# Two-layer transformer: gated FFNs, windowed or sparse self-attention, cross-attention, layer norm

A Trainium2 kernel in raw Bass, and a series of changes to it. Each change is traced through the code, then its result is given.

The kernel runs a list of stages (FFN up and out in parts of 8, 7 and 7 chunks, key/value projection, attention, output projection), and every engine follows that list, or the slab list `chunks` made from it, in its own instruction stream. Weight slabs pass through four slots: a DMA loads `w_raw`, the scalar engine rounds it into `w_hi`, another engine subtracts to give `w_lo`, and PE multiplies high and low pieces into PSUM and posts `slab_done`. In an up stage the scalar engine writes `gated`, the vector engine writes `hidden`, and `hi` and `lo` split `hidden` into `h_hi` and `h_lo`, with two buffers and two bank pairs in alternation. In attention, scores, row maxima, exps, transposes and value products form a pipeline over units. Only semaphores order the engines; the parts of one FFN share their up and out semaphores, so their counts run on from part to part.

## The inputs

The reference program's inputs, by name, type and shape:

~~~text
x: float32 [1, 512, 1024]
mem: float32 [1, 256, 1024]
ln_g: float32 [2, 4, 1024]
ln_b: float32 [2, 4, 1024]
ffn1_w_gate: float32 [2, 1024, 2816]
ffn1_w_up: float32 [2, 1024, 2816]
ffn1_w_down: float32 [2, 2816, 1024]
ffn2_w_gate: float32 [2, 1024, 2816]
ffn2_w_up: float32 [2, 1024, 2816]
ffn2_w_down: float32 [2, 2816, 1024]
xattn_w_q: float32 [2, 1024, 1024]
xattn_w_kv: float32 [2, 1024, 2048]
xattn_w_o: float32 [2, 1024, 1024]
swa_w_in: float32 [1, 1024, 1536]
swa_sinks: float32 [1, 16]
swa_w_out: float32 [1, 1024, 1024]
nsa_w_in: float32 [1, 1024, 1840]
nsa_cmp_pos: float32 [1, 2, 32, 64]
nsa_cmp_w1: float32 [1, 2, 32, 64, 64]
nsa_cmp_w2: float32 [1, 2, 64, 64]
nsa_w_out: float32 [1, 1024, 1024]
gla_w_in: float32 [0, 1024, 3088]
gla_w_gate2: float32 [0, 16, 512]
gla_b_gate: float32 [0, 512]
gla_norm_g: float32 [0, 256]
gla_w_out: float32 [0, 1024, 1024]
pool_w: float32 [0, 4, 256, 256]
pool_scale: float32 [0, 1024]
~~~

## The kernel

This version passes the check below. Parts that the changes do not touch are left out, as marked.

~~~python
from contextlib import ExitStack
from types import SimpleNamespace
import numpy as np
import concourse.bass as bass
from concourse import mybir
ALU = mybir.AluOpType
ACT = mybir.ActivationFunctionType
AX = mybir.AxisListType
F32 = mybir.dt.float32
F32R = mybir.dt.float32r
I32 = mybir.dt.int32
P = 128
D = 1024
KC = D // P
SEQ = 512
NT = SEQ // P
MEM = 256
MT = MEM // P
DEPTH = 2
HEADS = 16
FFN = 2816
FPARTS = (8, 7, 7)
NCMP = SEQ // 16 - 1
CL = 32
EPS = 1e-5
ALPHA = (2 * DEPTH) ** 0.25
MASKED = -1.0e34
SLOTS = 4
SLAB = KC * P
NLN = 4 * DEPTH
assert sum(FPARTS) * P == FFN
def head_pairs(kind):
    if kind == "swa":
        return [(i, i + 4) if e == 0 else (8 + i, 12 + i) for i in range(4) for e in range(2)]
    return [(c, c + 8) for c in range(8)]
def plan():
    stages, chunks = [], []
    def stage(kind, sizes, **more):
        stages.append(SimpleNamespace(kind=kind, s0=len(chunks), n=len(sizes), **more))
        chunks.extend(sizes)
    ln = 0
    def ffn(layer, which, ln):
        for part, nf in enumerate(FPARTS):
            h0 = sum(FPARTS[:part])
            stage("up", [KC] * (2 * nf), x=ln, part=part, nf=nf, h0=h0, w=(layer, which))
            stage("out", [nf] * KC, part=part, nf=nf, h0=h0, ln=ln, w=(layer, which),
                  first=part == 0, last=part == len(FPARTS) - 1, of="ffn")
    for layer in range(DEPTH):
        ffn(layer, 1, ln)
# ... lines 50 to 52 left out
        stage("att_" + kind, [KC] * KC, x=ln)
        stage("out", [KC] * KC, part=0, nf=KC, ln=ln, first=True, last=True, of=kind, w=(layer, 0))
        ln += 1
        stage("kv_x", [KC] * (2 * KC), x=ln, w=(layer, 0))
        stage("att_x", [KC] * KC, x=ln, w=(layer, 0))
        stage("out", [KC] * KC, part=0, nf=KC, ln=ln, first=True, last=True, of="x", w=(layer, 0))
        ln += 1
        ffn(layer, 2, ln)
        ln += 1
    return stages, chunks
def attention_units(kind):
    T = SimpleNamespace(kind=kind, units=[], groups=[], blocks=[])
    nblocks = 2 if kind == "x" else 4
    for b in range(nblocks):
        block = SimpleNamespace(b=b, first=len(T.units))
        for half in ((0,) if kind == "x" else (0, 1)):
            head = b if kind == "x" else 2 * b + half
            for br in (("cmp", "sel", "win") if kind == "nsa" else (kind,)):
# ... lines 71 to 78 left out
                for n, (i, keys) in enumerate(tiles):
                    if n == 0 or kind == "x":
                        T.groups.append(SimpleNamespace(g=len(T.groups), br=br, b=b, half=half, head=head,
                                                        first=len(T.units)))
                    g = T.groups[-1]
                    g.last = len(T.units)
                    T.units.append(SimpleNamespace(u=len(T.units), b=b, half=half, head=head, br=br, i=i,
                                                   keys=keys, g=g.g, first=n == 0, last=n == len(tiles) - 1))
        block.last = len(T.units) - 1
        block.groups = len(T.groups)
# ... lines 89 to 92 left out
def build(nc, io):
    stages, chunks = plan()
    total = len(chunks)
    with ExitStack() as ctx:
        def sb(name, shape, dt=F32):
            return ctx.enter_context(nc.sbuf_tensor(name, shape, dt))
        def sem(name):
            return ctx.enter_context(nc.semaphore(name))
# ... lines 101 to 154 left out
        rgate = small[:, 56:60]
        rowmax = small[:, 60:76]
        cmpmax = small[:, 76:80]
        bank = [ctx.enter_context(nc.psum_tensor(f"bank{i}", [P, 512], F32)) for i in range(8)]
        B_OT, B_PV, B_S, B_T, B_MU, B_VAR = 1, 2, 4, 6, 4, 5
# ... lines 160 to 177 left out
        for n, st in enumerate(stages):
            st.id = n
            if st.kind in ("up", "out") and st.part:
                st.sem = stages[n - 2].sem
                continue
# ... lines 183 to 186 left out
            elif st.kind.startswith("kv"):
                names = ("aevac", "devac", "memhi", "memlo", "gexp", "gadd", "gate", "blkk", "c1", "c1g", "c2", "c2e")
                if st.kind == "kv_x":
                    names = names[:2]
# ... lines 191 to 202 left out
        def prior(st, kind=None):
            return next(s for s in reversed(stages[:st.id]) if kind is None or s.kind == kind)
        block = ctx.enter_context(nc.Block())
        def raw_count(base, i):
            return 16 * (base // SLOTS + 1) + 16 * i
        @block.sync
        def _(sp):
            def load(base, i, src):
                if base >= SLOTS:
                    sp.wait_ge(lo_ready, base - SLOTS + 1 + SLOTS * i)
                slot = base % SLOTS
                sp.dma_start(w_raw[slot][:, 0:src.shape[-1]], src).then_inc(raw_landed[slot], 16)
            runs = []
            at = {7: 0, 8: 0}
            for s, n in enumerate(chunks):
                if s < SLOTS or s == SLOTS or runs[-1][2] != n:
                    runs.append([s, 0, n, at[n]])
                runs[-1][1] += 1
# ... lines 221 to 264 left out
            def split(base, i, n):
                slot = base % SLOTS
                pool.wait_ge(hi_ready, base + 1 + SLOTS * i)
                pool.tensor_tensor(w_lo[slot][:, 0:n * P], w_raw[slot][:, 0:n * P],
                                   w_hi[slot][:, 0:n * P].bitcast(F32), ALU.subtract).then_inc(lo_ready, 1)
# ... lines 270 to 278 left out
                for k in range(SLOTS * turns, count):
                    split(s + k, 0, n)
                s += count
        @block.scalar
        def _(act):
            def round_slab(base, i=0):
                if base >= total:
                    return
                slot = base % SLOTS
                act.wait_ge(raw_landed[slot], raw_count(base, i))
                if base >= SLOTS:
                    act.wait_ge(slab_done, base - SLOTS + 1 + SLOTS * i)
                act.activation(w_hi[slot][:], w_raw[slot][:], ACT.Copy).then_inc(hi_ready, 1)
            act.dma_start(x[:], io["x"]).then_inc(x_in, 16)
            act.dma_start(lng[:], io["ln_g"]).then_inc(consts_in, 16)
            act.dma_start(lnb[:], io["ln_b"]).then_inc(consts_in, 16)
            act.dma_start(sinks[:], io["sinks"]).then_inc(consts_in, 16)
            act.dma_start(mem_raw, io["mem"]).then_inc(mem_in, 16)
            act.wait_ge(x_in, 16)
            for k in range(KC):
                act.activation(x_hi[:, k, :], x[:, k, :], ACT.Copy).then_inc(x_hi0, 1)
            for s in range(SLOTS - 1):
                round_slab(s)
            def up(st):
                z = st.sem
                def gate(base, i, p, q):
                    round_slab(base + 3, i)
                    act.wait_ge(slab_done, base + 1 + SLOTS * i)
                    if st.part or q >= 2:
                        act.wait_ge(z.hidden, st.h0 + p - 1)
                    act.activation(gated[q % 2], bank[2 * (q % 2)][:], ACT.Silu).then_inc(z.gated, 1)
                    round_slab(base + 4, i)
                def hi(p, q):
                    act.wait_ge(z.hidden, st.h0 + p + 1)
                    act.activation(h_hi[:, bass.ds(p, 1), :].rearrange("p a t -> p (a t)"), hidden[q % 2],
                                   ACT.Copy).then_inc(z.hhi, 1)
                lead = 2 - st.nf % 2
                for p in range(lead):
                    gate(st.s0 + 2 * p, 0, p, p)
                    if p:
                        hi(p - 1, p - 1)
                with act.Fori(0, (st.nf - lead) // 2) as i:
                    for k in range(2):
                        q = lead + k
                        gate(st.s0 + 2 * q, i, q + 2 * i, q)
                        hi(q - 1 + 2 * i, q - 1)
                hi(st.nf - 1, st.nf - 1)
            def out(st):
                if st is final:
                    for k in range(3, KC):
                        round_slab(st.s0 + k)
                else:
                    with act.Fori(0, 2) as i:
                        for k in range(4):
                            round_slab(st.s0 + k + 3, i)
                if st.last:
                    norm(st)
# ... lines 336 to 350 left out
            def mem_split(st):
                z = st.sem
                act.wait_ge(mem_in, 16 * (memload[st.id] + 1))
                act.wait_ge(slab_done, st.s0)
                act.activation(mem_hi, mem_raw, ACT.Copy).then_inc(z.memhi, 1)
            def kv(st):
# ... lines 357 to 376 left out
                if st.kind == "kv_nsa":
# ... lines 378 to 383 left out
                    act.wait_ge(z.c2, 1)
                    act.activation(kcmpT, bank[6][:, 0:NCMP], ACT.Copy).then_inc(z.c2e, 1)
                    act.wait_ge(z.c2, 2)
                    for half in range(2):
                        act.activation(vcmp[:, 64 * half:64 * half + 64], bank[7 - 4 * half][0:NCMP, 0:64],
                                       ACT.Copy).then_inc(z.c2e, 1)
            def attention(st):
                z = st.sem
                kind = st.kind[4:]
                T = attention_units(kind)
                nslab = 2 if kind == "x" else 1
                slopes = slope_nsa if kind == "nsa" else slope_swa
                span = slice(0, 640) if kind == "nsa" else slice(640, 896)
                def q_evac(b, i):
                    for n in range(nslab):
                        c = nslab * b.b + n
                        round_slab(st.s0 + c + 3, i)
                        act.wait_ge(slab_done, st.s0 + c + 1 + SLOTS * i)
                        act.activation(qs[b.b % 2][:, n, :], bank[0][:], ACT.Copy,
                                       scale=1 / 16 if kind == "x" else 0.125).then_inc(z.q, 1)
                def bias(h, i):
                    if h >= 2:
                        last = max(u.u for u in T.units if u.head == h - 2)
                        act.wait_ge(z.add, last + 1 + T.n * i)
                    act.activation(biasb[h % 2][:, 0:span.stop - span.start], dist[:, span], ACT.Copy,
                                   scale=slopes[:, bass.ds(h + T.heads * i, 1)]).then_inc(z.bias, 1)
# ... lines 410 to 423 left out
                    src = bank[B_S + u.u % 2] if kind == "x" else sS[u.u % 2]
                    act.activation(prob[u.u % 2][:, 0:w], src[:, 0:w], ACT.Exp, bias=negm[:, slot:slot + 1],
                                   accum_out=sums[:, slot:slot + 1]).then_inc(z.p, 1)
                def sink(g, i):
                    h = T.groups[g].head
                    act.activation(sinkexp[:, 4 * (g % 4):4 * (g % 4) + 4], negm[:, 4 * (g % 4):4 * (g % 4) + 4],
                                   ACT.Exp, bias=sinks[:, bass.ds(h + T.heads * i, 1)]).then_inc(z.sink, 1)
                def probT_evac(u, i):
                    act.wait_ge(z.t, u.u + 1 + T.n * i)
                    if u.u >= 2:
                        act.wait_ge(z.pv, u.u - 1 + T.n * i)
                    if u.br == "cmp":
                        act.activation(probT[u.u % 2][0:NCMP, :], bank[B_T + u.u % 2][0:NCMP, :],
                                       ACT.Copy).then_inc(z.pt, 1)
                    else:
                        w = P * len(u.keys)
                        act.activation(probT[u.u % 2][:, 0:w], bank[B_T + u.u % 2][:, 0:w], ACT.Copy).then_inc(z.pt, 1)
                def out_hi(b, i):
                    for n in range(nslab):
                        c = nslab * b.b + n
                        act.wait_ge(z.ot, c + 1 + SLOTS * i)
                        act.activation(h_hi[:, bass.ds(c + SLOTS * i, 1), :].rearrange("p a t -> p (a t)"),
                                       bank[B_OT][:], ACT.Copy).then_inc(z.ohi, 1)
                if kind != "x":
                    act.wait_ge(dist_ready, 4)
                with act.Fori(0, SLOTS * 2 // (T.nb * nslab)) as i:
                    for t in range(T.n + 8):
                        for b in T.blocks:
                            if t == max(b.first - nslab, 0):
                                q_evac(b, i)
                        if kind != "x":
                            for h in range(T.heads):
                                first = min(u.u for u in T.units if u.head == h)
                                if t == max(first - 2, 0):
                                    bias(h, i)
                        if t < T.n:
                            softmax_exp(T.units[t], i)
                            if kind == "swa" and T.units[t].last:
                                sink(T.units[t].g, i)
                        if 1 <= t <= T.n:
                            probT_evac(T.units[t - 1], i)
                        for b in T.blocks:
                            if t == b.last + 6:
                                out_hi(b, i)
            for st in stages:
                if st.kind == "up":
                    up(st)
                elif st.kind == "out":
                    out(st)
                elif st.kind.startswith("kv"):
                    kv(st)
                else:
                    attention(st)
                if st.kind == "out" and st.of == "x" and st.w[0] + 1 < DEPTH:
                    act.dma_start(mem_raw, io["mem"]).then_inc(mem_in, 16)
        @block.vector
        def _(dve):
            dve.wait_ge(iota_done, 3)
            dve.tensor_copy(dist[:, 0:512], dist_i[:, 0:512]).then_inc(dist_f, 1)
            dve.tensor_scalar(dist[:, 512:640], dist_i[:, 512:640], 15.5, None, ALU.add).then_inc(dist_f, 1)
            dve.tensor_copy(dist[:, 640:896], dist_i[:, 640:896]).then_inc(dist_f, 1)
            dve.wait_ge(consts_in, 48)
            dve.wait_ge(x_in, 16)
            for k in range(KC):
                dve.wait_ge(x_hi0, k + 1)
                dve.tensor_tensor(x_lo[:, k, :], x[:, k, :], x_hi[:, k, :].bitcast(F32),
                                  ALU.subtract).then_inc(x_ready[0], 1)
            def up(st):
                z = st.sem
                def hid(base, i, p, q):
                    dve.wait_ge(z.gated, st.h0 + p + 1)
                    dve.wait_ge(slab_done, base + 2 + SLOTS * i)
                    if st.part or q >= 2:
                        dve.wait_ge(z.hhi, st.h0 + p - 1)
                        dve.wait_ge(z.hlo, st.h0 + p - 1)
                    dve.scalar_tensor_tensor(out=hidden[q % 2], in0=gated[q % 2], scalar=0.5,
                                             in1=bank[2 * (q % 2) + 1][:], op0=ALU.mult,
                                             op1=ALU.mult).then_inc(z.hidden, 1)
                def lo(p, q):
                    dve.wait_ge(z.hhi, st.h0 + p + 1)
                    dve.tensor_tensor(h_lo[:, bass.ds(p, 1), :].rearrange("p a t -> p (a t)"), hidden[q % 2],
                                      h_hi[:, bass.ds(p, 1), :].rearrange("p a t -> p (a t)").bitcast(F32),
                                      ALU.subtract).then_inc(z.hlo, 1)
                lead = 2 - st.nf % 2
                for p in range(lead):
                    hid(st.s0 + 2 * p, 0, p, p)
                    if p:
                        lo(p - 1, p - 1)
                with dve.Fori(0, (st.nf - lead) // 2) as i:
                    for k in range(2):
                        q = lead + k
                        hid(st.s0 + 2 * q, i, q + 2 * i, q)
                        lo(q - 1 + 2 * i, q - 1)
                lo(st.nf - 1, st.nf - 1)
            def out(st):
                z = st.sem
                dve.sem_inc(z.free, 2)
                if st.last:
                    dve.memset(ysum, 0.0).then_inc(ln.sum, 1)
                with dve.Fori(0, 2) as i:
                    for k in range(4):
                        j = k + 4 * i
                        xj = x[:, bass.ds(j, 1), :].rearrange("p a t -> p (a t)")
                        dve.wait_ge(slab_done, st.s0 + k + 1 + SLOTS * i)
                        if st.first:
                            dve.scalar_tensor_tensor(out=xj, in0=xj, scalar=ALPHA, in1=bank[k % 2][:],
                                                     op0=ALU.mult, op1=ALU.add).then_inc(z.free, 1)
                        else:
                            dve.tensor_tensor(xj, xj, bank[k % 2][:], ALU.add).then_inc(z.free, 1)
                        if st.last:
                            dve.wait_ge(z.free, (2 + KC) * st.part + 3 + j)
                            dve.wait_ge(ln.sum, (KC + 1) * st.ln + 1 + j)
                            dve.tensor_tensor(ysum, ysum, xj, ALU.add).then_inc(ln.sum, 1)
# ... lines 537 to 549 left out
                def lo(j):
                    dve.wait_ge(ln.xf, c0 + j + 1)
                    dve.tensor_tensor(x_lo[:, j, :], x[:, j, :], x_hi[:, j, :].bitcast(F32),
                                      ALU.subtract).then_inc(x_ready[st.ln + 1], 1)
# ... lines 554 to 592 left out
            def attention(st):
                z = st.sem
                kind = st.kind[4:]
                T = attention_units(kind)
                nslab = 2 if kind == "x" else 1
                links = [0]
                per_turn = {"swa": 2 * T.ng, "x": T.ng, "nsa": 0}[kind]
                if kind == "nsa":
                    per_turn = sum(6 if g.br == "cmp" else 3 for g in T.groups)
                def link(ins, i):
                    links[0] += 1
                    ins.then_inc(z.chain, 1)
                    dve.wait_ge(z.chain, links[0] + per_turn * i)
                def add(u, i):
                    dve.wait_ge(z.s, u.u + 1 + T.n * i)
                    slot = 4 * (u.g % 4) + (0 if kind == "x" else u.i)
                    src = bank[B_S + u.u % 2]
                    if kind == "x":
                        if u.u >= 4:
                            dve.wait_ge(z.p, u.u - 3 + T.n * i)
                        dve.reduce_max(rowmax[:, slot:slot + 1], src[:, 0:MEM], AX.X).then_inc(z.add, 1)
                        dve.wait_ge(z.add, u.u + 1 + T.n * i)
                        dve.tensor_scalar(negm[:, slot:slot + 1], rowmax[:, slot:slot + 1], -1.0, None,
                                          ALU.mult).then_inc(z.nm, 1)
                        return
                    dve.wait_ge(z.bias, u.head + 1 + T.heads * i)
                    if u.u >= 2:
                        dve.wait_ge(z.p, u.u - 1 + T.n * i)
                    bias = biasb[u.head % 2]
                    if u.br == "cmp":
                        def blocks(t):
                            return t.rearrange("p (i n) -> p i n", i=NT)[:, :, 0:NCMP]
                        s3 = blocks(sS[u.u % 2][:, 0:P])
                        m = cmpmax
                        link(dve.tensor_tensor(s3, blocks(src[:, 0:P]), blocks(bias[:, 512:640]), ALU.add), i)
                        link(dve.tensor_reduce(m, s3, AX.X, ALU.max), i)
                        link(dve.tensor_scalar(m, m, -1.0e29, None, ALU.max), i)
                        dve.tensor_tensor(s3, s3, m[:, :, None].to_broadcast([P, NT, NCMP]),
                                          ALU.subtract).then_inc(z.nm, 1)
                        dve.sem_inc(z.add, 1)
                        return
                    w = P * len(u.keys)
                    b0 = (SEQ if kind == "nsa" else 256) - w
                    dve.sem_inc(cleared, 1)
                    dve.tensor_tensor_reduce(sS[u.u % 2][:, 0:w], src[:, 0:w], bias[:, b0:b0 + w], 1.0, -3.0e38,
                                             ALU.add, ALU.max, rowmax[:, slot:slot + 1]).then_inc(z.add, 1)
                    dve.wait_ge(z.add, u.u + 1 + T.n * i)
                    if kind == "swa":
                        dve.tensor_scalar(negm[:, slot:slot + 1], rowmax[:, slot:slot + 1],
                                          sinks[:, bass.ds(u.head + T.heads * i, 1)], -1.0,
                                          ALU.max, ALU.mult).then_inc(z.nm, 1)
                    else:
                        dve.tensor_scalar(negm[:, slot:slot + 1], rowmax[:, slot:slot + 1], -1.0, None,
                                          ALU.mult).then_inc(z.nm, 1)
                def cmp_sum(u, i):
                    dve.wait_ge(z.p, u.u + 1 + T.n * i)
                    slot = 4 * (u.g % 4)
                    p3 = prob[u.u % 2][:, 0:P].rearrange("p (i n) -> p i n", i=NT)
                    dve.tensor_reduce(sums[:, slot:slot + 4], p3[:, :, 0:NCMP], AX.X, ALU.add).then_inc(z.csum, 1)
                def finish(g, i):
                    slot = 4 * (g.g % 4)
                    src = bank[B_PV + g.g % 2]
                    dve.wait_ge(z.p, g.last + 1 + T.n * i)
                    if kind == "x":
                        u = T.units[g.first]
                        r = rinv[:, g.g % 2:g.g % 2 + 1]
                        if g.g >= 2:
                            dve.wait_ge(z.fin, g.g - 1 + T.ng * i)
                        link(dve.reciprocal(r, sums[:, slot:slot + 1]), i)
                        dve.wait_ge(z.pv, u.u + 1 + T.n * i)
                        if u.first and g.b >= 2:
                            dve.wait_ge(z.ot, 2 * (g.b - 1) + SLOTS * i)
                        dst = otok[g.b % 2].rearrange("p (i d) -> p i d", i=NT)[:, u.i, :]
                        dve.tensor_scalar(dst, src[:, 0:256], r, None, ALU.mult).then_inc(z.fin, 1)
                        return
                    dst = otok[g.b % 2][:, 0:512].rearrange("p (i h d) -> p i h d", i=NT, h=2)[:, :, g.half, :]
                    s3 = src[:, 0:256].rearrange("p (i d) -> p i d", i=NT)
                    if kind == "swa":
                        dve.wait_ge(z.sink, g.g + 1 + T.ng * i)
                        link(dve.tensor_tensor(tot, sums[:, slot:slot + 4], sinkexp[:, slot:slot + 4], ALU.add), i)
                        link(dve.reciprocal(rinv, tot), i)
                        r = rinv
                    else:
                        br = ("cmp", "sel", "win").index(g.br)
                        if br == 0:
                            n = sum(v.br == "cmp" for v in T.groups[:g.g + 1])
                            dve.wait_ge(z.csum, n + 8 * i)
                            link(dve.tensor_scalar(tot, sums[:, slot:slot + 4], 1.0e-30, None, ALU.max), i)
                            link(dve.reciprocal(rinv, tot), i)
                        else:
                            link(dve.reciprocal(rinv, sums[:, slot:slot + 4]), i)
                        col = bass.ds(16 * br + g.head + T.heads * i, 1)
                        gt = gates[:, :, col].rearrange("p i a -> p (i a)")
                        link(dve.tensor_tensor(rgate, rinv, gt, ALU.mult), i)
                        r = rgate
                    dve.wait_ge(z.pv, g.last + 1 + T.n * i)
                    if g.b >= 2 and g.first == T.blocks[g.b].first:
                        dve.wait_ge(z.ot, g.b - 1 + SLOTS * i)
                    rb = r[:, :, None].to_broadcast([P, NT, 64])
                    if g.br in ("swa", "cmp"):
                        dve.tensor_tensor(dst, s3, rb, ALU.mult).then_inc(z.fin, 1)
                    else:
                        t3 = otmp.rearrange("p (i d) -> p i d", i=NT)
                        link(dve.tensor_tensor(t3, s3, rb, ALU.mult), i)
                        dve.wait_ge(z.fin, g.g + T.ng * i)
                        dve.tensor_tensor(dst, dst, t3, ALU.add).then_inc(z.fin, 1)
                def out_lo(b, i):
                    for n in range(nslab):
                        c = nslab * b.b + n
                        dve.wait_ge(z.ohi, c + 1 + SLOTS * i)
                        at = bass.ds(c + SLOTS * i, 1)
                        dve.tensor_tensor(h_lo[:, at, :].rearrange("p a t -> p (a t)"), bank[B_OT][:],
                                          h_hi[:, at, :].rearrange("p a t -> p (a t)").bitcast(F32),
                                          ALU.subtract).then_inc(z.olo, 1)
                with dve.Fori(0, SLOTS * 2 // (T.nb * nslab)) as i:
                    for t in range(T.n + 8):
                        if t < T.n:
# ... lines 710 to 729 left out
        def _(pe):
            def slab_ready(base, i):
                pe.wait_ge(hi_ready, base + 1 + SLOTS * i)
                pe.wait_ge(lo_ready, base + 1 + SLOTS * i)
            def product(base, dst, m_hi, m_lo, n, chunk_wait=None):
                slot = base % SLOTS
                for k in range(n):
                    if chunk_wait is not None:
                        pe.wait_ge(chunk_wait[0], chunk_wait[1] + k + 1)
                    w = slice(k * P, (k + 1) * P)
                    pe.matmul(dst, w_hi[slot][:, w], m_hi[:, k, :], start=k == 0, stop=False)
                    pe.matmul(dst, w_hi[slot][:, w], m_lo[:, k, :], start=False, stop=False)
                    last = pe.matmul(dst, w_lo[slot][:, w], m_hi[:, k, :], start=False, stop=k == n - 1)
                last.then_inc(slab_done, 1)
            def product_tok(base, dst, s_hi, s_lo, tiles):
                slot = base % SLOTS
                for i in range(tiles):
                    tok = slice(i * P, (i + 1) * P)
                    for k in range(KC):
                        w = slice(k * P, (k + 1) * P)
                        o = dst[:, i * P:(i + 1) * P]
                        pe.matmul(o, s_hi[:, k, tok], w_hi[slot][:, w], start=k == 0, stop=False)
                        pe.matmul(o, s_hi[:, k, tok], w_lo[slot][:, w], start=False, stop=False)
                        last = pe.matmul(o, s_lo[:, k, tok], w_hi[slot][:, w], start=False, stop=k == KC - 1)
                last.then_inc(slab_done, 1)
            def up(st):
                z = st.sem
                def pair(base, i, p, q):
                    for n, used in enumerate((z.gated, z.hidden)):
                        slab_ready(base + n, i)
                        if st.part or q >= 2:
                            pe.wait_ge(used, st.h0 + p - 1)
                        product(base + n, bank[2 * (q % 2) + n][:], x_hi, x_lo, KC,
                                (x_ready[st.x], 0) if q == 0 and n == 0 and st.part == 0 else None)
                if st.part:
                    pe.wait_ge(prior(st).sem.free, (2 + KC) * st.part)
                lead = 2 - st.nf % 2
                for p in range(lead):
                    pair(st.s0 + 2 * p, 0, p, p)
                with pe.Fori(0, (st.nf - lead) // 2) as i:
                    for k in range(2):
                        pair(st.s0 + 2 * (lead + k), i, lead + k + 2 * i, lead + k)
            def out(st):
                z = st.sem
                if st.of != "ffn":
                    pe.wait_ge(prior(st).sem.olo, KC)
                with pe.Fori(0, 2) as i:
                    for k in range(4):
                        slab_ready(st.s0 + k, i)
                        pe.wait_ge(z.free, (2 + KC) * st.part + k + 1 + 4 * i)
                        product(st.s0 + k, bank[k % 2][:], h_hi, h_lo, st.nf,
                                (prior(st).sem.hlo, st.h0) if st.of == "ffn" and k == 0 else None)
                if st.last:
                    pe.wait_ge(pool_set, 3 + 2 * HEADS + 1)
                    pe.wait_ge(ln.sum, (KC + 1) * (st.ln + 1))
                    pe.matmul(bank[B_MU][:], ones[:], ysum, start=True, stop=True).then_inc(ln.mu, 1)
                    for j in range(KC):
                        pe.wait_ge(ln.sq, KC * st.ln + j + 1)
                        pe.matmul(bank[B_VAR][:], ones[:], square[j % 4], start=j == 0,
# ... lines 789 to 832 left out
            def attention(st):
                z = st.sem
                kind = st.kind[4:]
                T = attention_units(kind)
                nslab = 2 if kind == "x" else 1
                def q_block(b, i):
                    for n in range(nslab):
                        c = nslab * b.b + n
                        slab_ready(st.s0 + c, i)
                        if c:
                            pe.wait_ge(z.q, c + SLOTS * i)
                        product(st.s0 + c, bank[0][:], x_hi, x_lo, KC,
                                (x_ready[st.x], 0) if kind == "x" and c == 0 else None)
                def scores(u, i):
                    if u.u == T.blocks[u.b].first:
                        pe.wait_ge(z.q, nslab * (u.b + 1) + SLOTS * i)
                    if u.u >= 2:
                        pe.wait_ge(z.p if kind == "x" else z.add, u.u - 1 + T.n * i)
# ... lines 851 to 867 left out
                def transposes(u, i):
                    pe.wait_ge(z.p, u.u + 1 + T.n * i)
                    if u.u >= 2:
                        pe.wait_ge(z.pt, u.u - 1 + T.n * i)
                    dst, src = bank[B_T + u.u % 2], prob[u.u % 2]
                    if u.br == "cmp":
                        for n in range(NT):
                            last = pe.transpose(dst[0:NCMP, n * P:(n + 1) * P], src[:, 32 * n:32 * n + NCMP], ident[:])
                    else:
                        for n in range(len(u.keys)):
                            last = pe.transpose(dst[:, n * P:(n + 1) * P], src[:, n * P:(n + 1) * P], ident[:])
                    last.then_inc(z.t, 1)
                def values(u, i):
                    pe.wait_ge(z.pt, u.u + 1 + T.n * i)
                    if u.first or kind == "x":
                        if u.g >= 2:
                            pe.wait_ge(z.fin, u.g - 1 + T.ng * i)
# ... lines 885 to 887 left out
                        for n in range(NT):
                            last = pe.matmul(dst[:, 64 * n:64 * n + 64], src[0:NCMP, n * P:(n + 1) * P], vcmp[:, c],
                                             start=True, stop=True)
                    elif kind == "x":
                        for n in range(MT):
                            last = pe.matmul(dst[:, 0:256], src[:, n * P:(n + 1) * P],
                                             memv[:, n, bass.ds(256 * u.b + 512 * i, 256)], start=n == 0, stop=n == MT - 1)
                    else:
                        v = {"sel": 0, "win": 1, "swa": u.b % 2}[u.br]
                        for n, key in enumerate(u.keys):
                            last = pe.matmul(dst[:, 64 * u.i:64 * u.i + 64], src[:, n * P:(n + 1) * P],
                                             vals[:, v, key, c], start=n == 0, stop=n == len(u.keys) - 1)
                    last.then_inc(z.pv, 1)
                def out_transpose(b, i):
                    pe.wait_ge(z.fin, b.groups + T.ng * i)
                    for n in range(nslab):
                        c = nslab * b.b + n
                        if c:
                            pe.wait_ge(z.olo, c + SLOTS * i)
                        for k in range(NT):
                            width = 256 if kind == "x" else P
                            last = pe.transpose(bank[B_OT][:, k * P:(k + 1) * P],
                                                otok[b.b % 2][:, width * k + n * P:width * k + (n + 1) * P], ident[:])
                        last.then_inc(z.ot, 1)
                before = prior(st)
                pe.wait_ge(before.sem.aevac, {"swa": 2, "nsa": 4, "x": KC}[kind])
                pe.wait_ge(before.sem.devac, {"swa": 2, "nsa": 2, "x": KC}[kind])
                if kind == "nsa":
                    pe.wait_ge(before.sem.c2e, 3)
                    pe.wait_ge(before.sem.gate, 1)
                with pe.Fori(0, SLOTS * 2 // (T.nb * nslab)) as i:
                    for t in range(T.n + 8):
                        for b in T.blocks:
                            if t == max(b.first - 2, 0):
                                q_block(b, i)
                        if t < T.n:
                            scores(T.units[t], i)
                        if 1 <= t <= T.n:
                            transposes(T.units[t - 1], i)
                        if 2 <= t <= T.n + 1:
                            values(T.units[t - 2], i)
                        for b in T.blocks:
                            if t == b.last + 5:
                                out_transpose(b, i)
            for st in stages:
                if st.kind == "up":
                    up(st)
                elif st.kind == "out":
                    out(st)
                elif st.kind.startswith("kv"):
                    kv(st)
                else:
                    attention(st)
def slabs(w):
    k, n = w.shape
    return w.reshape(k // P, P, n // P, P).transpose(2, 1, 0, 3).reshape(n // P, P, k)
def lay_out(a):
    w8, w7 = [], []
    def ffn(i, gate, up, down):
        g, u = slabs(a[gate][i]), slabs(a[up][i])
        at = 0
        for nf in FPARTS:
            w8.append(np.stack([g[at:at + nf], u[at:at + nf]], 1).reshape(2 * nf, P, D))
            d = slabs(a[down][i][at * P:(at + nf) * P])
            (w8 if nf == 8 else w7).append(d)
            at += nf
# ... lines 954 to 973 left out
    def feature_major(t, n):
        return np.ascontiguousarray(t.reshape(n, KC, P).transpose(2, 1, 0))
# ... lines 976 to 988 left out
def kernel(**inputs):
    import concourse.bacc as bacc
    from concourse.bass_utils import run_bass_kernel_spmd
    arrays = {k: np.ascontiguousarray(v) for k, v in lay_out({k: np.asarray(v) for k, v in inputs.items()}).items()}
    nc = bacc.Bacc("TRN2", target_bir_lowering=False, num_devices=1)
    io = {k: nc.dram_tensor(k + "_dram", v.shape, mybir.dt.from_np(v.dtype), kind="ExternalInput").ap()
          for k, v in arrays.items()}
    io["out"] = nc.dram_tensor("out_dram", (P, KC, SEQ), F32, kind="ExternalOutput").ap()
    build(nc, io)
    r = run_bass_kernel_spmd(nc, [{k + "_dram": v for k, v in arrays.items()}], core_ids=[0])
    return r.results[0]["out_dram"].transpose(2, 1, 0).reshape(1, SEQ, D)
~~~

## The check

Each version is built for the chip and then run in the instruction-level simulator with its race detector on. The run must end, and the outputs must be finite and agree with the reference within bounds. A version can fail by a data race (a PSUM bank conflict among them), a semaphore race, a deadlock, NaN or inf, wrong values, a read of memory that it has not written, or a refusal by the build. The simulator fills memory that was never written with NaN and refuses most reads of bytes that still belong to an earlier tile.

## Change 1, to the kernel above

~~~diff
--- before.py
+++ after.py
@@ -304,7 +304,7 @@
                 def gate(base, i, p, q):
                     round_slab(base + 3, i)
                     act.wait_ge(slab_done, base + 1 + SLOTS * i)
-                    if st.part or q >= 2:
+                    if q >= 1:
                         act.wait_ge(z.hidden, st.h0 + p - 1)
                     act.activation(gated[q % 2], bank[2 * (q % 2)][:], ACT.Silu).then_inc(z.gated, 1)
                     round_slab(base + 4, i)
@@ -493,7 +493,7 @@
                 def hid(base, i, p, q):
                     dve.wait_ge(z.gated, st.h0 + p + 1)
                     dve.wait_ge(slab_done, base + 2 + SLOTS * i)
-                    if st.part or q >= 2:
+                    if q >= 1:
                         dve.wait_ge(z.hhi, st.h0 + p - 1)
                         dve.wait_ge(z.hlo, st.h0 + p - 1)
                     dve.scalar_tensor_tensor(out=hidden[q % 2], in0=gated[q % 2], scalar=0.5,
@@ -757,7 +757,7 @@
                 def pair(base, i, p, q):
                     for n, used in enumerate((z.gated, z.hidden)):
                         slab_ready(base + n, i)
-                        if st.part or q >= 2:
+                        if q >= 1:
                             pe.wait_ge(used, st.h0 + p - 1)
                         product(base + n, bank[2 * (q % 2) + n][:], x_hi, x_lo, KC,
                                 (x_ready[st.x], 0) if q == 0 and n == 0 and st.part == 0 else None)
@@ -913,7 +913,7 @@
                 pe.wait_ge(before.sem.aevac, {"swa": 2, "nsa": 4, "x": KC}[kind])
                 pe.wait_ge(before.sem.devac, {"swa": 2, "nsa": 2, "x": KC}[kind])
                 if kind == "nsa":
-                    pe.wait_ge(before.sem.c2e, 3)
+                    pe.wait_ge(before.sem.c2e, 2)
                     pe.wait_ge(before.sem.gate, 1)
                 with pe.Fori(0, SLOTS * 2 // (T.nb * nslab)) as i:
                     for t in range(T.n + 8):
~~~

The change makes the buffer-reuse waits in gate, hid and pair depend on q >= 1 alone, and lowers the c2e threshold before nsa attention from 3 to 2. Two things are to be checked: whether bank[0], bank[1], gated[0] and hidden[0] have lost their earlier readers when a later part starts at q = 0, and whether both halves of vcmp are written before values reads them.

The parts begin at `h0` 0, 8 and 15. Between two parts the out stage fills bank[0] and bank[1] itself, and the vector engine gives `z.free` 2 plus one per chunk read. PE passes `pe.wait_ge(prior(st).sem.free, (2 + KC) * st.part)`, 10 or 20, before the next pair, so both banks are read out. For gated[0], the scalar engine's closing `hi` awaited `z.hidden` of 8 or 15, so every `hid` had read. For hidden[0], the closing `lo` awaits all of `z.hhi`, the out product awaits `z.hlo` of 8 or 15, and the new `hid` waits for a `slab_done` count that PE reaches only after that.

`z.c2e` rises once for kcmpT and once per half of vcmp, so 2 leaves the second half unconfirmed. But `values` opens with a wait on `z.pt`, posted by `probT_evac`, an activation issued after the kv stage. The Trainium skill's page "PSUM — Partial Sum Buffer" calls ScalarE's queue a strict FIFO, so both copies lie ahead of it.

Verdict: it passes the check.

Result: the version passed the check.

## Change 2, on top of change 1

~~~diff
--- before.py
+++ after.py
@@ -304,7 +304,7 @@
                 def gate(base, i, p, q):
                     round_slab(base + 3, i)
                     act.wait_ge(slab_done, base + 1 + SLOTS * i)
-                    if q >= 1:
+                    if st.part or q >= 2:
                         act.wait_ge(z.hidden, st.h0 + p - 1)
                     act.activation(gated[q % 2], bank[2 * (q % 2)][:], ACT.Silu).then_inc(z.gated, 1)
                     round_slab(base + 4, i)
@@ -913,7 +913,7 @@
                 pe.wait_ge(before.sem.aevac, {"swa": 2, "nsa": 4, "x": KC}[kind])
                 pe.wait_ge(before.sem.devac, {"swa": 2, "nsa": 2, "x": KC}[kind])
                 if kind == "nsa":
-                    pe.wait_ge(before.sem.c2e, 2)
+                    pe.wait_ge(before.sem.c2e, 3)
                     pe.wait_ge(before.sem.gate, 1)
                 with pe.Fori(0, SLOTS * 2 // (T.nb * nslab)) as i:
                     for t in range(T.n + 8):
~~~

The change gives gate its condition st.part or q >= 2 again and puts the c2e threshold back to 3, leaving hid and pair on q >= 1. Two things are to be checked: whether hi and lo have read hidden[0] before hid rewrites it at q = 0 of a later part, and whether bank[0] and bank[1] are drained before pair writes them there.

`lo` begins with `dve.wait_ge(z.hhi, st.h0 + p + 1)`. Its closing call has p = 7 in part 0 and p = 6 in part 1, so it awaits 8 and then 15, and the vector engine leaves a part only when every `hi` has read. Each `lo` adds one to `z.hlo`. In the following out stage PE's product with k == 0 receives `(prior(st).sem.hlo, st.h0)` and counts up to the same 8 or 15. The next part's `hid` stands behind `dve.wait_ge(slab_done, base + 2 + SLOTS * i)`, a count that needs a product issued after those waits. Both readers of hidden[0] are finished.

The out stage is also the last user of bank[0] and bank[1] before the new part. `z.free` gains 2 and then one per chunk that the vector engine has read, 10 per part. PE waits for `(2 + KC) * st.part`, 10 or 20, ahead of the first pair, so both banks are drained. The wait restored in `gate` asks for 7 or 14, already passed, and `z.c2e` does receive three increments.

Verdict: it passes the check.

Result: the version passed the check.

## Change 3, on top of change 1

~~~diff
--- before.py
+++ after.py
@@ -757,7 +757,7 @@
                 def pair(base, i, p, q):
                     for n, used in enumerate((z.gated, z.hidden)):
                         slab_ready(base + n, i)
-                        if q >= 1:
+                        if st.part or q >= 2:
                             pe.wait_ge(used, st.h0 + p - 1)
                         product(base + n, bank[2 * (q % 2) + n][:], x_hi, x_lo, KC,
                                 (x_ready[st.x], 0) if q == 0 and n == 0 and st.part == 0 else None)
@@ -913,7 +913,7 @@
                 pe.wait_ge(before.sem.aevac, {"swa": 2, "nsa": 4, "x": KC}[kind])
                 pe.wait_ge(before.sem.devac, {"swa": 2, "nsa": 2, "x": KC}[kind])
                 if kind == "nsa":
-                    pe.wait_ge(before.sem.c2e, 2)
+                    pe.wait_ge(before.sem.c2e, 3)
                     pe.wait_ge(before.sem.gate, 1)
                 with pe.Fori(0, SLOTS * 2 // (T.nb * nslab)) as i:
                     for t in range(T.n + 8):
~~~

The change gives pair its condition st.part or q >= 2 again and puts the c2e threshold back to 3, leaving gate and hid on q >= 1. Two things are to be checked: whether the previous part's last read of gated[0] precedes the gate that rewrites it at q = 0, and whether hi and lo have finished with hidden[0] before hid rewrites it there.

In part 0 the scalar engine ends `up` with `hi(st.nf - 1, st.nf - 1)`, whose first line is `act.wait_ge(z.hidden, st.h0 + p + 1)`. With p = 7 that is 8; in part 1, with h0 = 8 and p = 6, it is 15. `z.hidden` is posted by `hid`, the reader of `gated`. When the same engine reaches the next part's `gate` at q = 0, it has itself seen every earlier `hid` complete, the p = 6 one on gated[0] included.

hidden[0] has two readers. `hi` posts `z.hhi`, and the vector engine's closing `lo` waits for all 8 or 15 of them. `lo` posts `z.hlo`, and PE counts these up to 8 or 15 inside the first product of the out stage in between. The new `hid` then needs `slab_done` of `base + 2`, which includes a product that PE issues after that out stage. Both reads precede the write. The wait put back in `pair` asks for 7 or 14 and is already met; `z.c2e` gets its three increments from kcmpT and two halves of vcmp.

Verdict: it passes the check.

Result: the version passed the check.

## Change 4, on top of change 3

~~~diff
--- before.py
+++ after.py
@@ -652,7 +652,6 @@
                 def finish(g, i):
                     slot = 4 * (g.g % 4)
                     src = bank[B_PV + g.g % 2]
-                    dve.wait_ge(z.p, g.last + 1 + T.n * i)
                     if kind == "x":
                         u = T.units[g.first]
                         r = rinv[:, g.g % 2:g.g % 2 + 1]
@@ -757,7 +756,7 @@
                 def pair(base, i, p, q):
                     for n, used in enumerate((z.gated, z.hidden)):
                         slab_ready(base + n, i)
-                        if st.part or q >= 2:
+                        if q >= 1:
                             pe.wait_ge(used, st.h0 + p - 1)
                         product(base + n, bank[2 * (q % 2) + n][:], x_hi, x_lo, KC,
                                 (x_ready[st.x], 0) if q == 0 and n == 0 and st.part == 0 else None)
~~~

The change removes the z.p wait at the head of finish and moves the reuse wait in pair to q >= 1. Two things are to be checked: whether bank[0] and bank[1] have been read out before pair writes them at q = 0 of a later part, and whether the exp results in sums have landed before finish reads them, for every kind and for the last groups.

The out stage between two parts gives `z.free` 2 plus one per chunk read from bank[0] or bank[1]. PE awaits `(2 + KC) * st.part`, 10 or 20, before a later part's first pair, so both banks are read out.

In `finish`, `link(dve.reciprocal(rinv, sums[:, slot:slot + 4]), i)` stands before the wait on `z.pv`. The swa path first awaits `z.sink` and cmp awaits `z.csum`; sel and win now await nothing of their own. They lean on `add`, whose `dve.wait_ge(z.p, u.u - 1 + T.n * i)` confirms exps through the unit two back. Eight heads times three branches make 24 groups, so the last is group 23, win, with columns 12 to 15.

Its last `add`, for unit T.n - 1, awaits `z.p` of T.n - 2 and so confirms units through T.n - 3. No `add` follows. Group 22's `z.pv` wait reaches no further than the first win tile. The exps of units T.n - 2 and T.n - 1 write columns 14 and 15 through `accum_out`, and the reciprocal reads both unordered.

Verdict: it fails with a data race.

Result: the version failed with a data race.

~~~text
RaceCondition: Single-core race (core 0)
READ(small) without proper synchronization with prior op WRITE(small) which is Activation instruction #948, but this READ is only synchronized with Activation instructions through #947.
Prior Instruction I-4141 : ACT Activation wait:S[t_25]>=R[Activation_tmp_4121] out=[dt.float32@wk_set+2304:[[8704, 128], [1, 384]], dt.float32@small_set+30:[[96, 128], [1, 1]]] in=[dt.float32@wk_set+1280:[[8704, 128], [1, 384]], dt.float32@small_set+14:[[96, 128], [1, 1]], 1, 0] func=ActivationFunctionType.Exp  update:S[p_25]++1
Current Instruction I-8399 : DVE Reciprocal out=[dt.float32@small_set+52:[[96, 128], [1, 4]]] in=[dt.float32@small_set+28:[[96, 128], [1, 4]]]  update:S[chain_25]++1
~~~

## Change 5, on top of change 2

~~~diff
--- before.py
+++ after.py
@@ -304,7 +304,7 @@
                 def gate(base, i, p, q):
                     round_slab(base + 3, i)
                     act.wait_ge(slab_done, base + 1 + SLOTS * i)
-                    if st.part or q >= 2:
+                    if q >= 1:
                         act.wait_ge(z.hidden, st.h0 + p - 1)
                     act.activation(gated[q % 2], bank[2 * (q % 2)][:], ACT.Silu).then_inc(z.gated, 1)
                     round_slab(base + 4, i)
@@ -449,7 +449,7 @@
                 with act.Fori(0, SLOTS * 2 // (T.nb * nslab)) as i:
                     for t in range(T.n + 8):
                         for b in T.blocks:
-                            if t == max(b.first - nslab, 0):
+                            if t == max(b.first - 1, 0):
                                 q_evac(b, i)
                         if kind != "x":
                             for h in range(T.heads):
@@ -493,7 +493,7 @@
                 def hid(base, i, p, q):
                     dve.wait_ge(z.gated, st.h0 + p + 1)
                     dve.wait_ge(slab_done, base + 2 + SLOTS * i)
-                    if q >= 1:
+                    if q >= 2:
                         dve.wait_ge(z.hhi, st.h0 + p - 1)
                         dve.wait_ge(z.hlo, st.h0 + p - 1)
                     dve.scalar_tensor_tensor(out=hidden[q % 2], in0=gated[q % 2], scalar=0.5,
~~~

The change sets the reuse wait in gate to q >= 1 and in hid to q >= 2, and issues q_evac at b.first - 1 for every attention kind. Two things are to be checked: whether hi and lo have read hidden[1] before hid rewrites it at q = 1 in the loop, and whether the scalar engine can reach q_evac while q_block waits on z.q in x attention.

Part 1 has nf = 7 and h0 = 8, so lead is 1 and the loop runs q = 1 and 2 with p = q + 2i. The vector engine's trip 0 issues hid p = 1, lo p = 0, hid p = 2 and lo p = 1; trip 1 begins with hid p = 3. That `hid` has q = 1 and writes hidden[1], which lo p = 1 has just been issued to read.

At q = 1 it now awaits only `z.gated` of 12 and `slab_done`. Gate p = 3 confirms `z.hidden` of 10, which is hid p = 1; hid p = 2 confirmed `z.hlo` of 9, which is lo p = 0. `z.hlo` of 10 is awaited by no one before that write, so the write races with lo. The Trainium skill's page "VectorE: DVE Perf Modes" lets an op that is not held start early.

In x attention `q_block` at b.first - 2 awaits `z.q` between its two products. `q_evac` now follows that turn's `softmax_exp`, which needs scores queued behind `q_block`: a deadlock. The FFN comes earlier in `plan`, so the race is met first.

Verdict: it fails with a data race.

Result: the version failed with a data race.

~~~text
RaceCondition: Single-core race (core 0)
WRITE(wk) without proper synchronization with prior op READ(wk) which is DVE instruction #40, but this WRITE is only synchronized with DVE instructions through #38.
Prior Instruction I-5084 : DVE TensorTensor out=[dt.float32r@h_lo_set:R[DVE_tmp_5093][[6144, 128], [1, 512]]] in=[dt.float32@wk_set+1536:[[8704, 128], [1, 512]], dt.float32@h_hi_set:R[DVE_tmp_5091][[6144, 128], [1, 512]]] op=AluOpType.subtract  update:S[hlo_0]++1
[cut]
~~~

## Change 6, to the kernel above

~~~diff
--- before.py
+++ after.py
@@ -493,7 +493,7 @@
                 def hid(base, i, p, q):
                     dve.wait_ge(z.gated, st.h0 + p + 1)
                     dve.wait_ge(slab_done, base + 2 + SLOTS * i)
-                    if st.part or q >= 2:
+                    if q >= 2:
                         dve.wait_ge(z.hhi, st.h0 + p - 1)
                         dve.wait_ge(z.hlo, st.h0 + p - 1)
                     dve.scalar_tensor_tensor(out=hidden[q % 2], in0=gated[q % 2], scalar=0.5,
@@ -623,7 +623,7 @@
                         def blocks(t):
                             return t.rearrange("p (i n) -> p i n", i=NT)[:, :, 0:NCMP]
                         s3 = blocks(sS[u.u % 2][:, 0:P])
-                        m = cmpmax
+                        m = rowmax[:, 0:4]
                         link(dve.tensor_tensor(s3, blocks(src[:, 0:P]), blocks(bias[:, 512:640]), ALU.add), i)
                         link(dve.tensor_reduce(m, s3, AX.X, ALU.max), i)
                         link(dve.tensor_scalar(m, m, -1.0e29, None, ALU.max), i)
~~~

The change makes the hhi and hlo waits in hid depend on q >= 2 alone and keeps the cmp maxima in rowmax[:, 0:4] instead of cmpmax. Two things are to be checked: whether hi and lo have read hidden[1] before hid rewrites it at q = 1 of the seven-chunk parts, and whether rowmax[:, 0:4] holds no live sel or win maximum when a cmp unit uses it.

A seven-chunk part takes lead = 1 and then loops over q = 1 and q = 2. hidden[1] belongs to odd q: it is written by `hid` at q = 1 and read by `lo(q - 1 + 2 * i, q - 1)` when q is 2. So in part 1, lo p = 1 closes trip 0 and hid p = 3 opens trip 1 on the same buffer.

`lo` itself awaited `z.hhi` of 10, so `hi` is done with hidden[1]. For `lo` the matter differs. hid p = 3 has q = 1 and skips both waits; what remains is `z.gated` of 12 and `slab_done`. Behind these stand `z.hidden` waits of 10, which confirm hid p = 1, and the earlier hid p = 2 confirmed `z.hlo` of 9, lo p = 0. Nothing awaits the tenth `z.hlo` before that write, so hidden[1] is overwritten while `lo` may still read it.

rowmax[:, 0:4] is a second fault: head 1's sel group is group 4, slot 0, and writes those columns right after the cmp unit's unlinked subtraction reads them. `plan` puts an FFN ahead of attention, so hidden[1] breaks first.

Verdict: it fails with a data race.

Result: the version failed with a data race.

~~~text
RaceCondition: Single-core race (core 0)
WRITE(wk) without proper synchronization with prior op READ(wk) which is DVE instruction #40, but this WRITE is only synchronized with DVE instructions through #38.
Prior Instruction I-5088 : DVE TensorTensor out=[dt.float32r@h_lo_set:R[DVE_tmp_5097][[6144, 128], [1, 512]]] in=[dt.float32@wk_set+1536:[[8704, 128], [1, 512]], dt.float32@h_hi_set:R[DVE_tmp_5095][[6144, 128], [1, 512]]] op=AluOpType.subtract  update:S[hlo_0]++1
[cut]
~~~
